# A change to a kernel

A Trainium2 kernel in Tile for eight cores. Each change is traced through the code before it is run; then its result is given, and at the end why.

## The inputs

From the reference program:

~~~python
D_MODEL = 2048
BATCH = 1
SEQ = 256
DEPTH = 1
SWA_Q_HEADS = 16
SWA_KV_HEADS = 2
SWA_HEAD_DIM = 64
SWA_WINDOW = 128
GDN_HEADS = 4
GDN_HEAD_DIM = 128
GDN_CONV = 4
GDN_CHUNK = 64
N_MEM = 256
XA_HEADS = 4
XA_HEAD_DIM = 128
D_FF = 4 * D_MODEL
N_BRANCH = 3
RMS_EPS = 1e-6
L2_EPS = 1e-6
SWA_Q_W = SWA_Q_HEADS * SWA_HEAD_DIM
SWA_KV_W = SWA_KV_HEADS * SWA_HEAD_DIM
GDN_W = GDN_HEADS * GDN_HEAD_DIM
XA_W = XA_HEADS * XA_HEAD_DIM
IN_SPLITS = (SWA_Q_W, SWA_KV_W, SWA_KV_W, 3 * GDN_W, GDN_HEADS, GDN_HEADS, GDN_W, XA_W, N_BRANCH * D_MODEL)
IN_WIDTH = sum(IN_SPLITS)
kernel_name = 'hybrid_swa_sink_gdn_memxattn_relu2_block'
_drawn_inputs = setup_float32
def setup_float32(seed: int = 0) -> dict:
    key = jax.random.key(0)
    ks = jax.random.split(key, 20)
    f32 = jnp.float32
    L, D = DEPTH, D_MODEL
    def nrm(k, shape, scale):
        return jax.random.normal(k, shape, f32) * scale
    x = nrm(ks[0], (BATCH, SEQ, D), 1.0)
    mem = nrm(ks[1], (BATCH, N_MEM, D), 1.0)
    g_mix = 1.0 + nrm(ks[2], (L, D), 0.02)
    w_in = nrm(ks[3], (L, D, IN_WIDTH), D ** -0.5)
    sinks = nrm(ks[4], (L, SWA_Q_HEADS), 0.5)
    conv_w = nrm(ks[5], (L, GDN_CONV, 3 * GDN_W), GDN_CONV ** -0.5)
    a_log = jnp.log(jax.random.uniform(ks[6], (L, GDN_HEADS), f32, 1.0, 16.0))
    dt = jnp.exp(jax.random.uniform(ks[7], (L, GDN_HEADS), f32, math.log(1e-3), math.log(1e-1)))
    dt_bias = dt + jnp.log(-jnp.expm1(-dt))
    gdn_norm_w = 1.0 + nrm(ks[8], (L, GDN_HEAD_DIM), 0.02)
    g_mem = 1.0 + nrm(ks[9], (L, D), 0.02)
    w_mem_kv = nrm(ks[10], (L, D, 2 * XA_W), D ** -0.5)
    w_swa_up = nrm(ks[11], (L, SWA_Q_W, D), SWA_Q_W ** -0.5)
    w_gdn_up = nrm(ks[12], (L, GDN_W, D), GDN_W ** -0.5)
    w_xa_up = nrm(ks[13], (L, XA_W, D), XA_W ** -0.5)
    w_out = nrm(ks[14], (L, D, D), D ** -0.5)
    g_mlp = 1.0 + nrm(ks[15], (L, D), 0.02)
    w_mlp_in = nrm(ks[16], (L, D, D_FF), D ** -0.5)
    w_mlp_out = nrm(ks[17], (L, D_FF, D), D_FF ** -0.5)
    g_final = 1.0 + nrm(ks[18], (D,), 0.02)
    return {'x': x, 'mem': mem, 'g_mix': g_mix, 'w_in': w_in, 'sinks': sinks, 'conv_w': conv_w,
            'a_log': a_log, 'dt_bias': dt_bias, 'gdn_norm_w': gdn_norm_w, 'g_mem': g_mem,
            'w_mem_kv': w_mem_kv, 'w_swa_up': w_swa_up, 'w_gdn_up': w_gdn_up, 'w_xa_up': w_xa_up,
            'w_out': w_out, 'g_mlp': g_mlp, 'w_mlp_in': w_mlp_in, 'w_mlp_out': w_mlp_out,
            'g_final': g_final}
def setup_float32(seed=0):
    import zlib
    import numpy as np
    out = dict(_drawn_inputs(seed))
    spreads = {}
    factors = {'g_mix': 4.746,
     'sinks': 200.0,
     'gdn_norm_w': 23.003,
     'g_mem': 36.314,
     'g_mlp': 13.191,
     'g_final': 22.861}
    for name, (base, spread) in spreads.items():
        noise = np.random.default_rng([zlib.crc32(name.encode()), seed]).standard_normal(out[name].shape)
        drawn = base * np.exp(spread * noise) if base else spread * noise
        out[name] = __import__('jax').numpy.asarray(drawn.astype(out[name].dtype))
    for name, factor in factors.items():
        out[name] = (out[name] * factor).astype(out[name].dtype)
    return out
def setup_inputs():
    return {k: jnp.asarray(v).astype(jnp.bfloat16) for k, v in setup_float32(0).items()}
~~~

## The kernel

This version passes the check below. Parts that the changes do not touch are left out, as marked.

~~~python
import numpy as np
import ml_dtypes
import concourse.bass as bass
from concourse import mybir
from concourse.kernels.custom_comms.mesh import tile_mesh_einops_device
BF = mybir.dt.bfloat16
F32 = mybir.dt.float32
F32R = mybir.dt.float32r
OP = mybir.AluOpType
AF = mybir.ActivationFunctionType
GROUPS = [list(range(8))]
EPS = 1e-6
# ... lines 13 to 16 left out
def _consts():
    i = np.arange(128)
    part, free = i[:, None], i[None, :]
    ident = (part == free)
# ... lines 21 to 28 left out
    return ident.astype(ml_dtypes.bfloat16), pack.astype(ml_dtypes.bfloat16)
def kernel(tc, ins, outs):
    nc = tc.nc
    V, S, T, G, Y = nc.vector, nc.scalar, nc.tensor, nc.gpsimd, nc.sync
    pid = nc.partition_id()
    j2, hh, g4, i4 = pid // 2, pid % 2, pid // 4, pid % 4
    ident_np, pack_np = _consts()
    ident_d = nc.inline_tensor(ident_np, name="ident_c")
    pack_d = nc.inline_tensor(pack_np, name="pack_c")
# ... lines 38 to 43 stand in the diff
        P0 = es.enter_context(tc.sbuf_pool(name="persist", bufs=1))
        PW = es.enter_context(tc.sbuf_pool(name="wide", bufs=NW))
        pt_cm = tc.sbuf_pool(name="temps", bufs=1)
        PT = pt_cm.__enter__()
        PS = es.enter_context(tc.psum_pool(name="psum", bufs=1))
        def ps_mm(shape, name):
            return PS.tile(shape, F32, name=name, tag="mm", bufs=4)
        def ps_g(shape, name, dt=F32):
            return PS.tile(shape, dt, name=name, tag="g", bufs=2)
        def ps_t(shape, name, dt=BF):
            return PS.tile(shape, dt, name=name, tag="t", bufs=2)
        def wide(name, dt=BF):
            n = 4096 if dt == BF else 2048
            return PW.tile([128, n], dt, name=name, tag="w8")
        def act(o, i, f, **kw):
            return S.activation(o, i, f, **kw)
        def stt(o, a, s, b, op0, op1, **kw):
            return V.scalar_tensor_tensor(o, a, s, b, op0, op1, **kw)
        def exchange(o, i, name, **kw):
            tile_mesh_einops_device(tc, o, i, replica_groups=GROUPS, stream=name, **kw)
        bulk_q = []
        def bulk(o, i):
            d = Y.dma_start(out=o, in_=i)
            if len(bulk_q) >= DEPTH:
                tc.add_manual_dep(d.ins, bulk_q[-DEPTH].ins.name, DEP, reason="bounded loads in flight")
            bulk_q.append(d)
            return d
        def pk(n, w=128):
            return pack[:, 128 * n:128 * n + w]
# ... lines 73 to 97 stand in the diff
        Y.dma_start(out=pack[:], in_=pack_d[:, :])
        mt_w = wide("mt")
        mt = [mt_w[:, 2048 * h:2048 * h + 2048] for h in range(2)]
        for h in range(2):
# ... lines 102 to 108 stand in the diff
        bulk(wsq, w_in[:, :, bass.ds(pid * 128, 128)])
        bulk(wskv[:, :, 0:64], w_in[:, :, bass.ds(1024 + g4 * 64, 64)])
        bulk(wskv[:, :, 64:128], w_in[:, :, bass.ds(1152 + g4 * 64, 64)])
        xo = P0.tile([128, 2, 256], BF, name="xo")
        for h in range(2):
            G.dma_start(out=xo[:, h], in_=ins["x"][0, 128 * h:128 * h + 128, bass.ds(pid * 256, 256)])
        sinkb = P0.tile([128, 2], BF, name="sinkb")
        G.dma_start(out=sinkb[:], in_=ins["sinks"][0:1, bass.ds(pid * 2, 2)].broadcast_to([128, 2]))
        onesf = P0.tile([128, 128], F32, name="onesf")
        G.memset(onesf[:], 1.0)
        onesr = P0.tile([128, 128], F32R, name="onesr")
        G.tensor_copy(onesr[:], onesf[:])
        identf = P0.tile([128, 128], F32, name="identf")
# ... lines 122 to 128 left out
        epsc = P0.tile([128, 2], F32, name="epsc")
        V.memset(epsc[:, 0:1], EPS)
        V.memset(epsc[:, 1:2], 4 * EPS)
        hmask = P0.tile([128, 2], F32, name="hmask")
        V.memset(hmask[:], 0.0)
        V.memset(hmask[:, bass.ds(hh, 1)], 1.0)
        ss = P0.tile([128, 4], F32, name="ss")
        rs = P0.tile([128, 4], F32, name="rs")
        ssm = P0.tile([128, 4], F32, name="ssm")
        kvr = wide("kvr", F32)[:].rearrange("p (r f) -> p r f", r=8)
        junk, junk2 = [kvr.rearrange("p r f -> p (r f)")[:, 1024 * i:1024 * i + 1024].bitcast(BF) for i in range(2)]
        def rstd(o, i, n):
            act(o, i, AF.Ln, scale=1.0 / n, bias=epsc[:, 0:1])
            act(o, o, AF.Exp, scale=-0.5)
        rbc = P0.tile([128, 2, 256], F32, name="rbc")
        vec = P0.tile([128, 48], F32, name="vec")
        xg = wide("xg")[:].rearrange("p (k n) -> p k n", k=16)
        xr = [wide(f"xr{q}", F32R)[:].rearrange("p (k n) -> p k n", k=8) for q in range(2)]
        gs = PT.tile([128, 8, 132], BF, name="gs")
        G.memset(gs[:], 0.0)
        def rowbcast(which, scale):
            p = ps_t([128, 2, 128], f"prb{which}", F32)
            d = P0.tile([128, 2, 128], F32R, name=f"diag{which}")
            for h in range(2):
# ... lines 153 to 158 stand in the diff
            V.memset(warm[:], 0.0)
            pwarm = ps_g([128, 512], "pwarm")
# ... lines 161 to 168 stand in the diff
            xtp = []
            for h in range(2):
                for q in range(2):
                    p = PS.tile([128, 8, 128], BF, name=f"xtp{h}{q}", tag="mm", bufs=4)
                    for k in range(8):
# ... lines 174 to 180 stand in the diff
                    for k in range(8 * q, 8 * q + 8):
                        last_pg = T.matmul(pg[hl][:], wg[:, k, 128 * hl:128 * hl + 128], xg[:, k], start=k == 0, stop=k == 15)
            rowbcast(0, rs[:, 0:2])
            for hl in range(2):
                V.tensor_tensor(gs[:, 2 * hl, 3:131], pg[hl][:, 0:128], rbc[:, 0, 0:128], OP.mult)
                V.tensor_tensor(gs[:, 2 * hl + 1, 0:131], pg[hl][:, 125:256], rbc[:, 0, 125:256], OP.mult)
            last_dve = V.tensor_copy(gs[:, 4:8], gs[:, 0:4])
            vps2 = ps_t([128, 48], "vps2", BF)
# ... lines 189 to 204 stand in the diff
        ab = PT.tile([128, 2], F32, name="ab")
# ... lines 206 to 234 stand in the diff
        act(sc[:, 3:4], sc[:, 2:3], AF.Ln, bias=1.0)
        act(sc[:, 4:5], adf[:, 0:1], AF.Exp)
        stt(sc[:, 5:6], sc[:, 0:1], 0.0, sc[:, 3:4], OP.max, OP.add)
        stt(sc[:, 6:7], sc[:, 5:6], -1.0, sc[:, 4:5], OP.mult, OP.mult)
        act(sc[:, 7:8], ab[:, 1:2], AF.Exp, scale=-1.0)
        act(sc[:, 7:8], sc[:, 7:8], AF.Ln, bias=1.0)
        act(sc[:, 8:9], sc[:, 7:8], AF.Exp, scale=-1.0)
# ... lines 242 to 259 left out
        G.tensor_tensor(dTm[:], dT[:], upf[:], OP.mult)
        D4 = PT.tile([128, 4, 128], F32, name="D4")
        V.tensor_scalar(d1[:], d1[:], beta, None, OP.mult)
        G.tensor_tensor(dT[:], dT[:], row[:, 128:256], OP.mult)
        G.tensor_tensor(D4[:, 0], d1[:], pk(1), OP.mult)
        G.tensor_tensor(D4[:, 1], dT[:], pk(2), OP.mult)
        G.tensor_tensor(D4[:, 2], d1[:], pk(3), OP.mult)
        G.tensor_tensor(D4[:, 3], d1[:], pk(4), OP.mult)
        e1r = PT.tile([128, 128], F32, name="e1r")
        act(e1r[:], row[:, 0:128], AF.Exp)
        act(sc[:, 9:10], gc, AF.Exp)
# ... lines 271 to 295 stand in the diff
            V.tensor_tensor(Q1[:], f32(Q[:]), pq2[:, 0:2], OP.add)
# ... lines 297 to 308 stand in the diff
        S.copy(A2[:], ps1[:])
# ... lines 310 to 319 stand in the diff
        T.transpose(pkv[:, 0], s2[:, 2], identf[:])
        T.transpose(pkv[:, 1], f32(kh), identf[:])
        uwr = PT.tile([128, 2, 128], F32R, name="uwr")
        V.tensor_scalar(uwr[:, 0], pkv[:, 0], beta, None, OP.mult)
        V.tensor_scalar(uwr[:, 1], pkv[:, 1], sc[:, 10:11], None, OP.mult)
        kdec = PT.tile([128, 128], F32R, name="kdec")
        V.tensor_scalar(kdec[:], pkv[:, 1], sc[:, 13:14], None, OP.mult)
        qd = PT.tile([128, 128], F32, name="qd")
        stt(qd[:], f32(qh), DSC, e1r[:], OP.mult, OP.mult)
        ps5 = ps_g([128, 4, 128], "ps5")
        T.matmul(ps5[:, 2], AB[:, 1], AB[:, 0], start=True, stop=True)
# ... lines 331 to 451 stand in the diff
        S.copy(kd[:], pkd[:])
        pvt = ps_t([128, 2, 128], "pvt")
        for t in range(2):
# ... lines 455 to 465 stand in the diff
            stt(sm[:, a, 0:128], pw[:, 0:128], 0.125, mask[:, 128:256], OP.mult, OP.add)
# ... lines 467 to 474 stand in the diff
        V.tensor_tensor(wst[:, 3], skf, wst[:, 1], OP.subtract)
        act(wst[:, 3], wst[:, 3], AF.Exp)
        sp = sm
        for n in range(2):
            c = slice(0, 128) if n == 0 else slice(128, 384)
            for a in range(2):
                i = 2 * n + a
                act(sp[:, a, c], sm[:, a, c], AF.Exp, bias=wst[:, 2, i:i + 1], accum_out=wst[:, 4, i:i + 1])
        V.tensor_tensor(wst[:, 5], wst[:, 3], wst[:, 4], OP.add)
        V.reciprocal(wst[:, 5], wst[:, 5])
        spn = PT.tile([128, 2, 384], BF, name="spn")
        for n in range(2):
            c = slice(0, 128) if n == 0 else slice(128, 384)
# ... lines 488 to 516 stand in the diff
        xst = PT.tile([128, 4], F32, name="xst")
        V.tensor_reduce(xst[:, 0:1], psx[:], mybir.AxisListType.X, OP.max)
        V.tensor_scalar(xst[:, 1:2], xst[:, 0:1], -XS, None, OP.mult)
        xp = PT.tile([128, 256], F32, name="xp")
        act(xp[:], psx[:], AF.Exp, scale=XS, bias=xst[:, 1:2], accum_out=xst[:, 2:3])
# ... lines 522 to 538 stand in the diff
            for m in range(2):
                T.transpose(p[:, m], xo[:, h, 128 * m:128 * m + 128], ident[:])
            S.copy(xres[:, h], p[:])
        wmi = [wide(f"wmi{c}")[:].rearrange("p (k n) -> p k n", k=16) for c in range(4)]
        def load_wmi(piece, after):
            c, e = piece // 2, piece % 2
            d = bulk(wmi[c][:, 8 * e:8 * e + 8], kv("w_mlp_in")[:, 8 * e:8 * e + 8, bass.ds(pid * 1024 + 256 * c, 256)])
            tc.add_manual_dep(d.ins, after.ins.name, DEP, reason="between exchanges")
        load_wmi(0, sin_op)
        wmo = []
# ... lines 549 to 603 stand in the diff
            for m in range(2):
                for r in range(16):
                    mo = T.matmul(p[:, m], wout[:, r, 128 * m:128 * m + 128], gm[h][:, r // 2, r % 2], start=r == 0, stop=r == 15)
            if h == 0:
                load_wmi(3, mo)
            V.tensor_tensor(ht[:], p[:], xres[:, h], OP.add)
            V.tensor_tensor(hs[:], ht[:], vec[:, 45:47].unsqueeze(2).broadcast_to([128, 2, 128]), OP.mult)
            t = PL.tile([128, 8, 2, 128], BF, name=f"g3{h}")
            exchange(t[:].rearrange("p r m f -> p r (m f)"), hs[:].rearrange("p m f -> p (m f)"), f"h{h}",
# ... lines 613 to 618 stand in the diff
                p = ps_mm([128, 2, 128], f"pmi{h}{c}")
                for e in range(2):
                    for k in range(16):
                        mi = T.matmul(p[:, e], wmi[c][:, k, 128 * e:128 * e + 128], g3[h][:, k // 2, k % 2],
                                      start=k == 0, stop=k == 15)
                        if c + h + e + k == 0:
                            for piece in range(4, 8):
                                load_wmi(piece, mi)
                            for cc in range(4):
                                for f in range(2):
                                    bulk(wmo[cc][:, 4 * f:4 * f + 4], wmo_d[:, 4 * f:4 * f + 4, 512 * cc:512 * cc + 512])
# ... lines 630 to 686 left out
~~~

## The check

Each version is built for the chip and then run in the instruction-level simulator with its race detector on. The run must end, and the outputs must be finite and agree with the reference within bounds. A version can fail by a data race, a semaphore race, a deadlock, NaN or inf, wrong values, a read of memory that it has not written, or a refusal by the build. The simulator fills memory that was never written with NaN and refuses most reads of bytes that still belong to an earlier tile. Tile gives a tile its slot at its first write; tiles of one tag take their slots in the order in which the code first writes them, while other ready work may be reordered; a deadlock over slots is found when the kernel is built. The race detector takes semaphore waits and drains, with what follows from them, as order. Queue order serves between TensorE's matmuls and transposes, except in the row-tile case below; on another engine it does not order a compute instruction's write after an earlier compute instruction's read, whatever the distance. It also counts as data races, when nothing orders them, two engines on one PSUM bank and 32-partition quadrant, reads included; two matmuls from different row tiles of one tiling mode into one bank and quadrant; and two Pool instructions in which different Q7 cores both read or both write the same 16 partitions, the cores being counted from each operand's start partition. A wait on an engine's compute instruction covers its earlier compute instructions. Most reads of SBUF or PSUM bytes last written under another tensor's name are refused, padding included.

## Change 1, to the kernel above

~~~diff
--- before.py
+++ after.py
@@ -38,6 +38,7 @@
     w_in = ins["w_in"][0].rearrange("(k p) n -> p k n", p=128)
     out = outs[0][0]
     from contextlib import ExitStack
+    from collections import deque
     DEP = mybir.DependencyInfo(mybir.DependencyClass.Sync, mybir.DependencyReason.DATA)
     es = ExitStack()
     with es:
@@ -73,25 +74,26 @@
         ident = P0.tile([128, 128], BF, name="ident")
         xt_w = wide("xt")
         xt = [xt_w[:, 2048 * h:2048 * h + 2048] for h in range(2)]
-        vrow = P0.tile([32, 128], BF, name="vrow")
+        vrow = P0.tile([16, 128], BF, name="vrow")
         vrow2 = P0.tile([16, 128], BF, name="vrow2")
         Y.dma_start(out=xt[0], in_=ins["x"][0, 0:128])
         S.dma_start(out=vrow[0:16], in_=ins["g_mix"][0].rearrange("(k p) -> k p", p=128))
         S.dma_start(out=ident[:], in_=ident_d[:, :])
         Y.dma_start(out=xt[1], in_=ins["x"][0, 128:256])
-        S.dma_start(out=vrow[16:32], in_=ins["g_mem"][0].rearrange("(k p) -> k p", p=128))
         wg = wide("wg")[:].rearrange("p (k n) -> p k n", k=16)
         gcol = 1280 + i4 * 512 + g4 * 256 + ((i4 + 1) // 4) * 8
         for c in range(2):
             bulk(wg[:, 8 * c:8 * c + 8], w_in[:, 8 * c:8 * c + 8, bass.ds(gcol, 256)])
+        S.preload_act_table_set("natural_log_exp_and_others")
         for m in range(3):
-            S.dma_start(out=vrow2[4 * m:4 * m + 4], in_=ins["conv_w"][0, :, bass.ds(512 * m + j2 * 128, 128)])
-        S.dma_start(out=vrow2[12:13], in_=ins["gdn_norm_w"][0:1])
-        S.dma_start(out=vrow2[13:15], in_=ins["g_mlp"][0, bass.ds(pid * 256, 256)].rearrange("(k p) -> k p", p=128))
-        S.preload_act_table_set("natural_log_exp_and_others")
+            G.dma_start(out=vrow2[4 * m:4 * m + 4], in_=ins["conv_w"][0, :, bass.ds(512 * m + j2 * 128, 128)])
+        G.dma_start(out=vrow2[12:13], in_=ins["gdn_norm_w"][0:1])
+        G.dma_start(out=vrow2[13:15], in_=ins["g_mlp"][0, bass.ds(pid * 256, 256)].rearrange("(k p) -> k p", p=128))
         adt = P0.tile([128, 2], BF, name="adt")
         G.dma_start(out=adt[:, 0:1], in_=ins["a_log"][0:1, bass.ds(j2, 1)].broadcast_to([128, 1]))
         G.dma_start(out=adt[:, 1:2], in_=ins["dt_bias"][0:1, bass.ds(j2, 1)].broadcast_to([128, 1]))
+        gmem = P0.tile([128, 16], BF, name="gmem")
+        G.dma_start(out=gmem[:], in_=ins["g_mem"][0].rearrange("(p k) -> p k", k=16))
         wab = P0.tile([128, 16, 8], BF, name="wab")
         Y.dma_start(out=wab[:], in_=w_in[:, :, 2816:2824])
         pack = P0.tile([128, 7 * 128 + 256], BF, name="pack")
@@ -102,7 +104,7 @@
             bulk(mt[h], ins["mem"][0, 128 * h:128 * h + 128])
         wx = wide("wx")[:].rearrange("p (a k n) -> p a k n", a=2, k=16)
         wkv8, wqc = wx[:, 0], wx[:, 1]
-        bulk(wkv8, ins["w_mem_kv"][0].rearrange("(k p) n -> p k n", p=128))
+        bulk(wkv8, ins["w_mem_kv"][0].rearrange("(p k) n -> p k n", k=16))
         bulk(wqc, w_in[:, :, bass.ds(3336 + j2 * 128, 128)])
         ws = wide("ws")[:].rearrange("p (a k n) -> p a k n", a=2, k=16)
         wsq, wskv = ws[:, 0], ws[:, 1]
@@ -153,6 +155,10 @@
                 V.tensor_scalar(d[:, h], identf[:], scale[:, h:h + 1], None, OP.mult)
                 T.matmul(p[:, h], onesr[:], d[:, h], start=True, stop=True)
             V.tensor_copy(rbc[:, which], p[:].rearrange("p h f -> p (h f)"))
+        mt_t = {}
+        wkvf = wide("wkvf", F32R)[:].rearrange("p (k n) -> p k n", k=16)
+        wqcf = wide("wqcf", F32R)[:].rearrange("p (k n) -> p k n", k=16)
+        mr = [wide(f"mr{q}", F32R)[:].rearrange("p (k n) -> p k n", k=8) for q in range(2)]
         ET = mybir.EngineType
         with tc.manual_schedule(engines={ET.PE, ET.DVE, ET.Activation}):
             warm = P0.tile([128, 512], BF, name="warm")
@@ -161,8 +167,8 @@
             for n in range(8):
                 T.matmul(pwarm[:], warm[:, 0:128], warm[:], start=True, stop=True)
             vps = ps_t([128, 48], "vps", BF)
-            T.transpose(vps[:, 0:32], vrow[:], ident[0:32, 0:32])
-            V.tensor_copy(vec[:, 0:32], vps[:, 0:32])
+            T.transpose(vps[:, 0:16], vrow[:], ident[0:16, 0:16])
+            V.tensor_copy(vec[:, 0:16], vps[:, 0:16])
             act(junk, xt[0], AF.Square, accum_out=ss[:, 0:1])
             act(junk, xt[1], AF.Square, accum_out=ss[:, 1:2])
             rstd(rs[:, 0:2], ss[:, 0:2], 2048)
@@ -174,7 +180,7 @@
                         T.transpose(p[:, k], xt[h][:, 128 * (8 * q + k):128 * (8 * q + k) + 128], ident[:])
                     V.tensor_tensor(xg[:, 8 * q:8 * q + 8, 128 * h:128 * h + 128], p[:],
                                     vec[:, 8 * q:8 * q + 8].unsqueeze(2).broadcast_to([128, 8, 128]), OP.mult)
-                    S.copy(xr[q][:, :, 128 * h:128 * h + 128], p[:])
+                    last_act = S.copy(xr[q][:, :, 128 * h:128 * h + 128], p[:])
             pg = [ps_g([128, 256], f"pg{hl}") for hl in range(2)]
             for q in range(2):
                 for hl in range(2):
@@ -189,16 +195,68 @@
             last_pe = T.transpose(vps2[:, 0:15], vrow2[0:15], ident[0:15, 0:15])
             V.tensor_copy(vec[:, 32:47], vps2[:, 0:15])
         dg = PT.tile([128, 12, 128], BF, name="dg")
-        for c in range(12):
-            V.tensor_scalar(dg[:, c], ident[:], vec[:, 32 + c:33 + c], None, OP.mult)
+        with tc.issue_after(last_dve.ins):
+            for c in range(12):
+                V.tensor_scalar(dg[:, c], ident[:], vec[:, 32 + c:33 + c], None, OP.mult)
         gr = PT.tile([128, 8, 132], BF, name="gr")
         exchange(gr[:], gs[:], "a2a", rearrange="R p S f -> S p R f")
-        qk4 = PT.tile([128, 4, 132], BF, name="qk4")
-        V.tensor_copy(qk4[:], gr[:, bass.ds(g4 * 4, 4)])
+        pool_anchor = [x for x in nc.cur_bb.bb.instructions if x.engine == ET.Pool][-1]
+        with tc.issue_after(pool_anchor):
+            for wd, wsrc, gv in ((wkvf, wkv8, gmem), (wqcf, wqc, vec)):
+                for c in range(4):
+                    G.tensor_tensor(wd[:, 4 * c:4 * c + 4], wsrc[:, 4 * c:4 * c + 4],
+                                    gv[:, 4 * c:4 * c + 4].unsqueeze(2).broadcast_to([128, 4, 128]), OP.mult)
+        with tc.issue_after(last_dve.ins):
+            adf = PT.tile([128, 2], F32, name="adf")
+            V.tensor_copy(adf[:], adt[:])
+            sk4 = PT.tile([128, 2, 2], F32, name="sk4")
+            V.tensor_copy(sk4[:], sinkb[:].unsqueeze(1).broadcast_to([128, 2, 2]))
+            for c in range(2):
+                stt(junk2[:, 0:1024], mt[1][:, 1024 * c:1024 * c + 1024], 1.0, mt[1][:, 1024 * c:1024 * c + 1024], OP.mult, OP.mult,
+                    accum_out=ssm[:, 2 + c:3 + c])
+        with tc.issue_after(last_act.ins):
+            for c in range(2):
+                act(junk[:, 0:1024], mt[0][:, 1024 * c:1024 * c + 1024], AF.Square, accum_out=ssm[:, c:c + 1])
+        V.tensor_tensor(ss[:, 2:4], ssm[:, 0:4:2], ssm[:, 1:4:2], OP.add)
+        rstd(rs[:, 2:4], ss[:, 2:4], 2048)
+        wgate = []
+        for b in range(3):
+            wt = wide(f"wgate{b}")[:].rearrange("p (k n) -> p k n", k=16)
+            for c in range(2):
+                bulk(wt[:, 8 * c:8 * c + 8], w_in[:, 8 * c:8 * c + 8, bass.ds(3848 + 2048 * b + pid * 256, 256)])
+            wgate.append(wt)
+        wup = wide("wup")[:].rearrange("p (k n) -> p k n", k=16)
+        kv = lambda n: ins[n][0].rearrange("(k p) n -> p k n", p=128)
+        bulk(wup[:, 0:8], kv("w_swa_up")[:, :, bass.ds(pid * 256, 256)])
+        bulk(wup[:, 12:16], kv("w_xa_up")[:, :, bass.ds(pid * 256, 256)])
+        bulk(wup[:, 8:12], kv("w_gdn_up")[:, :, bass.ds(pid * 256, 256)])
+        wout = wide("wout")[:].rearrange("p (k n) -> p k n", k=16)
+        for c in range(2):
+            bulk(wout[:, 8 * c:8 * c + 8], kv("w_out")[:, 8 * c:8 * c + 8, bass.ds(pid * 256, 256)])
+        queue = deque()
+        def fill(n):
+            while n > 0 and queue:
+                queue.popleft()()
+                n -= 1
+        def fill_all():
+            fill(len(queue))
+        def later(mms, done):
+            for n, (o, a, b, st, sp_) in enumerate(mms):
+                def go(o=o, a=a, b=b, st=st, sp_=sp_, last=n == len(mms) - 1):
+                    T.matmul(o, a, b, start=st, stop=sp_)
+                    if last:
+                        done()
+                queue.append(go)
+        order = tc.manual_schedule(engines={ET.PE})
+        order.__enter__()
         pab = ps_t([128, 2, 8], "pab", F32)
         for h in range(2):
             for k in range(16):
-                T.matmul(pab[:, h], xg[:, k, 128 * h:128 * h + 128], wab[:, k], start=k == 0, stop=k == 15)
+                if h + k == 0:
+                    with tc.issue_after(last_pe.ins):
+                        T.matmul(pab[:, h], xg[:, k, 128 * h:128 * h + 128], wab[:, k], start=True, stop=False)
+                else:
+                    T.matmul(pab[:, h], xg[:, k, 128 * h:128 * h + 128], wab[:, k], start=k == 0, stop=k == 15)
         abs_ = PT.tile([128, 2, 8], F32, name="abs_")
         for h in range(2):
             V.tensor_scalar(abs_[:, h], pab[:, h], rs[:, h:h + 1], None, OP.mult)
@@ -206,29 +264,20 @@
         abf = abs_[:].rearrange("p h c -> p (h c)")
         V.tensor_copy(ab[:, 0:1], abf[:, bass.ds(hh * 8 + j2, 1)])
         V.tensor_copy(ab[:, 1:2], abf[:, bass.ds(hh * 8 + j2 + 4, 1)])
-        cv = ps_g([128, 3, 128], "cv")
-        for m in range(3):
-            for t in range(4):
-                T.matmul(cv[:, m], dg[:, 4 * m + t], qk4[:, m, t:t + 128], start=t == 0, stop=t == 3)
-        th = PT.tile([128, 3, 128], F32, name="th")
-        act(th[:], cv[:], AF.Exp, scale=-1.0)
-        act(th[:], th[:], AF.Ln, bias=1.0)
-        act(th[:], th[:], AF.Exp, scale=-1.0)
-        s2 = PT.tile([128, 3, 128], F32, name="s2")
-        V.tensor_tensor(s2[:], th[:], cv[:], OP.mult)
-        sq = PT.tile([128, 2, 128], F32R, name="sq")
-        act(sq[:], s2[:, 0:2], AF.Square)
-        pss = ps_g([128, 2, 128], "pss")
-        T.matmul(pss[:], onesr[:], sq[:], start=True, stop=True)
-        rn = PT.tile([128, 2, 128], F32, name="rn")
-        act(rn[:], pss[:], AF.Ln, bias=epsc[:, 0:1])
-        act(rn[:], rn[:], AF.Exp, scale=-0.5)
-        qkh = PT.tile([128, 2, 128], F32R, name="qkh")
-        V.tensor_tensor(qkh[:], s2[:, 0:2], rn[:], OP.mult)
-        qh, kh = qkh[:, 0], qkh[:, 1]
+        for q in range(2):
+            for h in range(2):
+                p = PS.tile([128, 8, 128], BF, name=f"mtp{h}{q}", tag="mm", bufs=4)
+                for k in range(8):
+                    T.transpose(p[:, k], mt[h][:, 8 * q + k::16], ident[:])
+                for e in range(2):
+                    o, a = mr[q][:, 4 * e:4 * e + 4, 128 * h:128 * h + 128], p[:, 4 * e:4 * e + 4]
+                    if e:
+                        S.copy(o, a)
+                    else:
+                        V.tensor_copy(o, a)
+        qk4 = PT.tile([128, 4, 132], BF, name="qk4")
+        V.tensor_copy(qk4[:], gr[:, bass.ds(g4 * 4, 4)])
         sc = PT.tile([128, 16], F32, name="sc")
-        adf = PT.tile([128, 2], F32, name="adf")
-        V.tensor_copy(adf[:], adt[:])
         V.tensor_tensor(sc[:, 0:1], ab[:, 0:1], adf[:, 1:2], OP.add)
         stt(sc[:, 1:2], sc[:, 0:1], -1.0, sc[:, 0:1], OP.mult, OP.min)
         act(sc[:, 2:3], sc[:, 1:2], AF.Exp)
@@ -271,25 +320,62 @@
         V.tensor_tensor(sc[:, 10:11], sc[:, 9:10], beta, OP.mult)
         V.tensor_scalar(sc[:, 12:13], gc, row[:, 127:128], None, OP.subtract)
         act(sc[:, 13:14], sc[:, 12:13], AF.Exp, scale=-1.0)
+        cv = ps_g([128, 3, 128], "cv")
+        for m in range(3):
+            for t in range(4):
+                T.matmul(cv[:, m], dg[:, 4 * m + t], qk4[:, m, t:t + 128], start=t == 0, stop=t == 3)
+        th = PT.tile([128, 3, 128], F32, name="th")
+        act(th[:], cv[:], AF.Exp, scale=-1.0)
+        act(th[:], th[:], AF.Ln, bias=1.0)
+        act(th[:], th[:], AF.Exp, scale=-1.0)
+        s2 = PT.tile([128, 3, 128], F32, name="s2")
+        V.tensor_tensor(s2[:], th[:], cv[:], OP.mult)
+        sq = PT.tile([128, 2, 128], F32R, name="sq")
+        act(sq[:], s2[:, 0:2], AF.Square)
+        rowbcast(1, rs[:, 2:4])
+        pmk = ps_mm([128, 256], "pmk")
+        kvs = PT.tile([128, 256], F32, name="kvs")
+        qc = PT.tile([128, 128], F32, name="qc")
+        def kv_done():
+            V.tensor_tensor(kvs[:], pmk[:], rbc[:, 1], OP.mult)
+            exchange(kvr, kvs[:], "kv", repeat="R p f -> S p R f")
+        later([(pmk[:], wkvf[:, k], mr[k // 8][:, k % 8], k == 0, k == 15) for k in range(16)], kv_done)
+        pqc = ps_mm([128, 128], "pqc")
+        def qc_done():
+            V.tensor_tensor(qc[:], pqc[:], rbc[:, 0, bass.ds(hh * 128, 128)], OP.mult)
+        later([(pqc[:], wqcf[:, k], xr[k // 8][:, k % 8, bass.ds(hh * 128, 128)], k == 0, k == 15) for k in range(16)], qc_done)
+        qT = PT.tile([128, 256], BF, name="qT")
+        kvT = PT.tile([128, 256], BF, name="kvT")
+        pq = ps_mm([128, 256], "pq")
+        pkvs = ps_mm([128, 256], "pkvs")
+        later([(pq[:], wsq[:, k], xg[:, k], k == 0, k == 15) for k in range(16)],
+              lambda: V.tensor_tensor(qT[:], pq[:], rbc[:, 0], OP.mult))
+        later([(pkvs[:], wskv[:, k], xg[:, k], k == 0, k == 15) for k in range(16)],
+              lambda: V.tensor_tensor(kvT[:], pkvs[:], rbc[:, 0], OP.mult))
+        pss = ps_g([128, 2, 128], "pss")
+        T.matmul(pss[:], onesr[:], sq[:], start=True, stop=True)
+        fill(6)
+        rn = PT.tile([128, 2, 128], F32, name="rn")
+        act(rn[:], pss[:], AF.Ln, bias=epsc[:, 0:1])
+        act(rn[:], rn[:], AF.Exp, scale=-0.5)
+        qkh = PT.tile([128, 2, 128], F32R, name="qkh")
+        V.tensor_tensor(qkh[:], s2[:, 0:2], rn[:], OP.mult)
+        qh, kh = qkh[:, 0], qkh[:, 1]
         DSC = 128.0 ** -0.5
         pkk = ps_g([128, 2, 128], "pkk")
         T.matmul(pkk[:], kh, qkh[:], start=True, stop=True)
-        zt = PT.tile([128, 128], F32, name="zt")
-        act(zt[:], qk4[:, 3, 3:131], AF.Exp, scale=-1.0)
-        act(zt[:], zt[:], AF.Ln, bias=1.0)
-        act(zt[:], zt[:], AF.Exp, scale=-1.0)
-        zs = PT.tile([128, 128], F32, name="zs")
-        stt(zs[:], qk4[:, 3, 3:131], vec[:, 44:45], zt[:], OP.mult, OP.mult)
+        fill(4)
         L4 = PT.tile([128, 4, 128], F32R, name="L4")
         kk = pkk[:, 1].unsqueeze(1).broadcast_to([128, 2, 128])
         V.tensor_tensor(L4[:, 0:2], kk, D4[:, 0:2], OP.mult)
         def f32(t):
             return t.bitcast(F32)
-        def double(n, A, B, Q):
+        def double(n, A, Q, nf):
             pq2 = ps_g([128, 3, 128], f"dq{n}")
             T.matmul(pq2[:, 2], A[:, 0], A[:, 1], start=True, stop=True)
             T.matmul(pq2[:, 0], A[:, 1], Q[:, 0], start=True, stop=True)
             T.matmul(pq2[:, 1], Q[:, 0], A[:, 1], start=True, stop=True)
+            fill(nf)
             b4 = PT.tile([128, 128], F32R, name=f"b4{n}")
             S.copy(b4[:], pq2[:, 2])
             Q1 = PT.tile([128, 2, 128], F32R, name=f"q1{n}")
@@ -297,12 +383,14 @@
             pq4 = ps_g([128, 2, 128], f"dr{n}")
             T.matmul(pq4[:, 0], b4[:], Q1[:, 0], start=True, stop=True)
             T.matmul(pq4[:, 1], Q1[:, 0], b4[:], start=True, stop=True)
+            fill(nf)
             Q2 = PT.tile([128, 2, 128], F32R, name=f"q2{n}")
             V.tensor_tensor(Q2[:], f32(Q1[:]), pq4[:], OP.add)
             return Q2
         ps1 = ps_g([128, 2, 128], "ps1")
         T.matmul(ps1[:, 0], L4[:, 1], L4[:, 0], start=True, stop=True)
         T.matmul(ps1[:, 1], L4[:, 0], L4[:, 1], start=True, stop=True)
+        fill(4)
         Q0 = PT.tile([128, 2, 128], F32R, name="Q0")
         V.tensor_tensor(Q0[:], identf[:].unsqueeze(1).broadcast_to([128, 2, 128]), f32(L4[:, 0:2]), OP.subtract)
         A2 = PT.tile([128, 2, 128], F32R, name="A2")
@@ -310,10 +398,11 @@
         V.tensor_tensor(L4[:, 2:4], kk, D4[:, 2:4], OP.mult)
         qkt = PT.tile([128, 128], F32R, name="qkt")
         stt(qkt[:], pkk[:, 0], DSC, dTm[:], OP.mult, OP.mult)
-        X8 = double(0, A2, None, Q0)
+        X8 = double(0, A2, Q0, 5)
         ps4 = ps_g([128, 2, 128], "ps4")
         T.matmul(ps4[:, 0], X8[:, 1], L4[:, 2], start=True, stop=True)
         ps4_mm = T.matmul(ps4[:, 1], L4[:, 2], X8[:, 1], start=True, stop=True)
+        fill(4)
         AB = PT.tile([128, 2, 128], F32R, name="AB")
         S.copy(AB[:], ps4[:])
         pkv = ps_t([128, 2, 128], "pkv", F32)
@@ -331,121 +420,60 @@
         T.matmul(ps5[:, 3], AB[:, 0], AB[:, 1], start=True, stop=True)
         T.matmul(ps5[:, 0], AB[:, 1], X8[:, 0], start=True, stop=True)
         T.matmul(ps5[:, 1], X8[:, 0], AB[:, 1], start=True, stop=True)
+        fill(5)
         A2b = PT.tile([128, 2, 128], F32R, name="A2b")
         S.copy(A2b[:], ps5[:, 2:4])
         Q0b = PT.tile([128, 2, 128], F32R, name="Q0b")
         V.tensor_tensor(Q0b[:], f32(X8[:]), ps5[:, 0:2], OP.subtract)
-        X = double(1, A2b, None, Q0b)
+        X = double(1, A2b, Q0b, 5)
         ps8 = ps_g([128, 3, 128], "ps8")
         T.matmul(ps8[:, 0], L4[:, 3], X[:, 1], start=True, stop=True)
         T.matmul(ps8[:, 1:3], X[:, 1], uwr[:], start=True, stop=True)
+        fill(6)
         PTt = PT.tile([128, 128], F32R, name="PTt")
         S.copy(PTt[:], ps8[:, 0])
         w0 = PT.tile([128, 2, 128], F32R, name="w0")
         V.tensor_copy(w0[:], ps8[:, 1:3])
         ps9 = ps_g([128, 2, 128], "ps9")
         T.matmul(ps9[:], PTt[:], w0[:], start=True, stop=True)
+        fill(6)
         uw = PT.tile([128, 2, 128], F32R, name="uw")
         V.tensor_tensor(uw[:], f32(w0[:]), ps9[:], OP.subtract)
+        zt = PT.tile([128, 128], F32, name="zt")
+        act(zt[:], qk4[:, 3, 3:131], AF.Exp, scale=-1.0)
+        act(zt[:], zt[:], AF.Ln, bias=1.0)
+        act(zt[:], zt[:], AF.Exp, scale=-1.0)
+        zs = PT.tile([128, 128], F32, name="zs")
+        stt(zs[:], qk4[:, 3, 3:131], vec[:, 44:45], zt[:], OP.mult, OP.mult)
+        fill_all()
         psl = ps_g([128, 128], "psl")
-        psl_mm = T.matmul(psl[:], kdec[:], uw[:, 0], start=True, stop=True)
+        T.matmul(psl[:], kdec[:], uw[:, 0], start=True, stop=True)
         ssend = PT.tile([128, 128], BF, name="ssend")
         V.tensor_copy(ssend[:], psl[:])
         srecv = PT.tile([128, 8, 128], BF, name="srecv")
         exchange(srecv[:], ssend[:], "state", repeat="R p f -> S p R f")
-        def gdn_out(po, o, n):
+        def out_start(po, n):
             osq = PT.tile([128, 128], F32R, name=f"osq{n}")
             act(osq[:], po[:], AF.Square)
             oz = PT.tile([128, 128], F32, name=f"oz{n}")
             V.tensor_tensor(oz[:], po[:], zs[:], OP.mult)
+            return osq, oz
+        def out_end(osq, oz, n):
             pos = ps_g([128, 128], f"pos{n}")
             T.matmul(pos[:], onesr[:], osq[:], start=True, stop=True)
             orr = PT.tile([128, 128], F32, name=f"orr{n}")
             rstd(orr[:], pos[:], 128)
-            V.tensor_tensor(o[:], oz[:], orr[:], OP.mult)
+            V.tensor_tensor(sb[n][:], oz[:], orr[:], OP.mult)
+            exchange(gb[n][:], sb[n][:], f"gdn{n}", repeat="R p f -> S p R f")
         gb = [P0.tile([128, 8, 128], BF, name=f"gb{h}") for h in range(2)]
         sb = [PT.tile([128, 128], BF, name=f"sb{h}") for h in range(2)]
         po0 = ps_g([128, 128], "po0")
         T.matmul(po0[:], uw[:, 0], qkt[:], start=True, stop=True)
-        gdn_out(po0, sb[0], 0)
-        exchange(gb[0][:], sb[0][:], "gdn0", repeat="R p f -> S p R f")
+        o0 = out_start(po0, 0)
         pqw = ps_g([128, 128], "pqw")
         T.matmul(pqw[:], uw[:, 1], qkt[:], start=True, stop=True)
         zz = PT.tile([128, 128], F32R, name="zz")
         V.tensor_tensor(zz[:], qd[:], pqw[:], OP.subtract)
-        sin = PT.tile([128, 128], F32R, name="sin")
-        sin_op = V.tensor_scalar(sin[:], srecv[:].rearrange("p r f -> p (r f)")[:, bass.ds(j2 * 256, 128)], hmask[:, 1:2], None, OP.mult)
-        po = ps_g([128, 128], "po")
-        T.matmul(po[:], uw[:, 0], qkt[:], start=True, stop=False)
-        T.matmul(po[:], sin[:], zz[:], start=False, stop=True)
-        gdn_out(po, sb[1], 1)
-        exchange(gb[1][:], sb[1][:], "gdn1", repeat="R p f -> S p R f")
-        with tc.issue_after(last_dve.ins):
-            for c in range(2):
-                stt(junk2[:, 0:1024], mt[1][:, 1024 * c:1024 * c + 1024], 1.0, mt[1][:, 1024 * c:1024 * c + 1024], OP.mult, OP.mult,
-                    accum_out=ssm[:, 2 + c:3 + c])
-        for c in range(2):
-            act(junk[:, 0:1024], mt[0][:, 1024 * c:1024 * c + 1024], AF.Square, accum_out=ssm[:, c:c + 1])
-        V.tensor_tensor(ss[:, 2:4], ssm[:, 0:4:2], ssm[:, 1:4:2], OP.add)
-        rstd(rs[:, 2:4], ss[:, 2:4], 2048)
-        rowbcast(1, rs[:, 2:4])
-        wkvf = wide("wkvf", F32R)[:].rearrange("p (k n) -> p k n", k=16)
-        wqcf = wide("wqcf", F32R)[:].rearrange("p (k n) -> p k n", k=16)
-        for wd, wsrc, v0 in ((wkvf, wkv8, 16), (wqcf, wqc, 0)):
-            for c in range(4):
-                G.tensor_tensor(wd[:, 4 * c:4 * c + 4], wsrc[:, 4 * c:4 * c + 4],
-                                vec[:, v0 + 4 * c:v0 + 4 * c + 4].unsqueeze(2).broadcast_to([128, 4, 128]), OP.mult)
-        mr = [wide(f"mr{q}", F32R)[:].rearrange("p (k n) -> p k n", k=8) for q in range(2)]
-        with tc.issue_after(last_pe.ins):
-            for q in range(2):
-                for h in range(2):
-                    p = PS.tile([128, 8, 128], BF, name=f"mtp{h}{q}", tag="mm", bufs=4)
-                    for k in range(8):
-                        T.transpose(p[:, k], mt[h][:, 128 * (8 * q + k):128 * (8 * q + k) + 128], ident[:])
-                    for e in range(2):
-                        o, a = mr[q][:, 4 * e:4 * e + 4, 128 * h:128 * h + 128], p[:, 4 * e:4 * e + 4]
-                        if e:
-                            S.copy(o, a)
-                        else:
-                            V.tensor_copy(o, a)
-            pmk = ps_mm([128, 256], "pmk")
-            for k in range(16):
-                T.matmul(pmk[:], wkvf[:, k], mr[k // 8][:, k % 8], start=k == 0, stop=k == 15)
-        kvs = PT.tile([128, 256], F32, name="kvs")
-        V.tensor_tensor(kvs[:], pmk[:], rbc[:, 1], OP.mult)
-        exchange(kvr, kvs[:], "kv", repeat="R p f -> S p R f")
-        pqc = ps_mm([128, 128], "pqc")
-        with tc.issue_after(last_pe.ins):
-            for k in range(16):
-                T.matmul(pqc[:], wqcf[:, k], xr[k // 8][:, k % 8, bass.ds(hh * 128, 128)], start=k == 0, stop=k == 15)
-        qc = PT.tile([128, 128], F32, name="qc")
-        V.tensor_tensor(qc[:], pqc[:], rbc[:, 0, bass.ds(hh * 128, 128)], OP.mult)
-        wgate = []
-        for b in range(3):
-            wt = wide(f"wgate{b}")[:].rearrange("p (k n) -> p k n", k=16)
-            for c in range(2):
-                bulk(wt[:, 8 * c:8 * c + 8], w_in[:, 8 * c:8 * c + 8, bass.ds(3848 + 2048 * b + pid * 256, 256)])
-            wgate.append(wt)
-        wup = wide("wup")[:].rearrange("p (k n) -> p k n", k=16)
-        kv = lambda n: ins[n][0].rearrange("(k p) n -> p k n", p=128)
-        bulk(wup[:, 0:8], kv("w_swa_up")[:, :, bass.ds(pid * 256, 256)])
-        bulk(wup[:, 12:16], kv("w_xa_up")[:, :, bass.ds(pid * 256, 256)])
-        bulk(wup[:, 8:12], kv("w_gdn_up")[:, :, bass.ds(pid * 256, 256)])
-        wout = wide("wout")[:].rearrange("p (k n) -> p k n", k=16)
-        for c in range(2):
-            bulk(wout[:, 8 * c:8 * c + 8], kv("w_out")[:, 8 * c:8 * c + 8, bass.ds(pid * 256, 256)])
-        sa = PT.tile([128, 384], BF, name="sa")
-        with tc.issue_after(ps4_mm.ins):
-            pq = ps_mm([128, 256], "pq")
-            for k in range(16):
-                T.matmul(pq[:], wsq[:, k], xg[:, k], start=k == 0, stop=k == 15)
-            qT = PT.tile([128, 256], BF, name="qT")
-            V.tensor_tensor(qT[:], pq[:], rbc[:, 0], OP.mult)
-            pkvs = ps_mm([128, 256], "pkvs")
-            for k in range(16):
-                T.matmul(pkvs[:], wskv[:, k], xg[:, k], start=k == 0, stop=k == 15)
-        kvT = PT.tile([128, 256], BF, name="kvT")
-        V.tensor_tensor(kvT[:], pkvs[:], rbc[:, 0], OP.mult)
         pkd = ps_mm([128, 256], "pkd")
         T.matmul(pkd[:], pack[0:64, 6 * 128:7 * 128], kvT[0:64], start=True, stop=True)
         kd = PT.tile([128, 256], BF, name="kd")
@@ -455,11 +483,25 @@
             T.transpose(pvt[:, t], kvT[:, 128 * t:128 * t + 128], ident[:])
         vt = PT.tile([128, 2, 64], BF, name="vt")
         S.copy(vt[:], pvt[:, :, 64:128])
+        out_end(*o0, 0)
+        tg = P0.tile([128, 2, 3, 2, 128], BF, name="tg")
+        def gate(h, b):
+            tk = slice(128 * h, 128 * h + 128)
+            p = ps_mm([128, 2, 128], f"pgt{h}{b}")
+            def done():
+                gt = P0.tile([128, 2, 128], F32, name=f"gt{h}{b}", tag="gt", bufs=2)
+                V.tensor_tensor(gt[:], p[:], rbc[:, 0, tk].unsqueeze(1).broadcast_to([128, 2, 128]), OP.mult)
+                V.tensor_scalar(gt[:], gt[:], -80.0, None, OP.max)
+                act(gt[:], gt[:], AF.Exp, scale=-1.0)
+                act(gt[:], gt[:], AF.Ln, bias=1.0)
+                act(tg[:, h, b], gt[:], AF.Exp, scale=-1.0)
+            later([(p[:, m], wgate[b][:, k, 128 * m:128 * m + 128], xg[:, k, tk], k == 0, k == 15)
+                   for m in range(2) for k in range(16)], done)
         mask = pack[:, 7 * 128:7 * 128 + 256]
         sm = PT.tile([128, 2, 384], F32, name="sm")
         for a in range(2):
             r = slice(64 * a, 64 * a + 64)
-            pw = ps_mm([128, 384], f"pw{a}")
+            pw = ps_t([128, 384], f"pw{a}", F32)
             T.matmul(pw[:, 128:384], qT[r, 128:256], kd[r, :], start=True, stop=True)
             T.matmul(pw[:, 0:128], qT[r, 0:128], kd[r, 0:128], start=True, stop=True)
             stt(sm[:, a, 128:384], pw[:, 128:384], 0.125, mask, OP.mult, OP.add)
@@ -467,8 +509,6 @@
         wst = PT.tile([128, 6, 4], F32, name="wst")
         V.tensor_reduce(wst[:, 0, 0:2], sm[:, :, 0:128], mybir.AxisListType.X, OP.max)
         V.tensor_reduce(wst[:, 0, 2:4], sm[:, :, 128:384], mybir.AxisListType.X, OP.max)
-        sk4 = PT.tile([128, 2, 2], F32, name="sk4")
-        V.tensor_copy(sk4[:], sinkb[:].unsqueeze(1).broadcast_to([128, 2, 2]))
         skf = sk4[:].rearrange("p a b -> p (a b)")
         V.tensor_tensor(wst[:, 1], wst[:, 0], skf, OP.max)
         V.tensor_scalar(wst[:, 2], wst[:, 1], -1.0, None, OP.mult)
@@ -488,29 +528,11 @@
             for a in range(2):
                 i = 2 * n + a
                 V.tensor_scalar(spn[:, a, c], sp[:, a, c], wst[:, 5, i:i + 1], None, OP.mult)
-        pst = ps_t([128, 6, 128], "pst")
-        for a in range(2):
-            for t in range(3):
-                T.transpose(pst[:, 3 * a + t], spn[:, a, 128 * t:128 * t + 128], ident[:])
-        spt = PT.tile([128, 6, 128], BF, name="spt")
-        S.copy(spt[:], pst[:])
-        pso = ps_mm([128, 256], "pso")
-        for a in range(2):
-            r = slice(64 * a, 64 * a + 64)
-            T.matmul(pso[r, 0:128], vt[:, 0], spt[:, 3 * a], start=True, stop=True)
-            T.matmul(pso[r, 128:256], vt[:, 0], spt[:, 3 * a + 1], start=True, stop=False)
-            T.matmul(pso[r, 128:256], vt[:, 1], spt[:, 3 * a + 2], start=False, stop=True)
-        S.copy(sa[:, 0:256], pso[:])
         kvrf = kvr.rearrange("p r f -> p (r f)")
         mk = PT.tile([128, 256], F32, name="mk")
         V.tensor_copy(mk[:], kvrf[:, bass.ds(j2 * 256, 256)])
         mvT = PT.tile([128, 256], F32, name="mvT")
         V.tensor_copy(mvT[:], kvrf[:, bass.ds(j2 * 256 + 1024, 256)])
-        pmv = ps_t([128, 2, 128], "pmv", F32)
-        for t in range(2):
-            T.transpose(pmv[:, t], mvT[:, 128 * t:128 * t + 128], identf[:])
-        mv = PT.tile([128, 2, 128], BF, name="mv")
-        S.copy(mv[:], pmv[:])
         psx = ps_mm([128, 256], "psx")
         T.matmul(psx[:], qc[:], mk[:], start=True, stop=True)
         XS = 128.0 ** -0.5
@@ -522,17 +544,49 @@
         V.reciprocal(xst[:, 3:4], xst[:, 2:3])
         xpn = PT.tile([128, 256], BF, name="xpn")
         V.tensor_scalar(xpn[:], xp[:], xst[:, 3:4], None, OP.mult)
+        pmv = ps_t([128, 2, 128], "pmv", F32)
+        for t in range(2):
+            T.transpose(pmv[:, t], mvT[:, 128 * t:128 * t + 128], identf[:])
+        mv = PT.tile([128, 2, 128], BF, name="mv")
+        S.copy(mv[:], pmv[:])
+        for b in range(3):
+            gate(0, b)
+        fill(40)
+        sin = PT.tile([128, 128], F32R, name="sin")
+        sin_op = V.tensor_scalar(sin[:], srecv[:].rearrange("p r f -> p (r f)")[:, bass.ds(j2 * 256, 128)], hmask[:, 1:2], None, OP.mult)
+        po = ps_g([128, 128], "po")
+        T.matmul(po[:], uw[:, 0], qkt[:], start=True, stop=False)
+        T.matmul(po[:], sin[:], zz[:], start=False, stop=True)
+        o1 = out_start(po, 1)
+        fill(12)
+        out_end(*o1, 1)
+        pst = ps_t([128, 6, 128], "pst")
+        for a in range(2):
+            for t in range(3):
+                T.transpose(pst[:, 3 * a + t], spn[:, a, 128 * t:128 * t + 128], ident[:])
+        spt = PT.tile([128, 6, 128], BF, name="spt")
+        S.copy(spt[:], pst[:])
         pxt = ps_t([128, 2, 128], "pxt")
         for t in range(2):
             T.transpose(pxt[:, t], xpn[:, 128 * t:128 * t + 128], ident[:])
         xpt = PT.tile([128, 2, 128], BF, name="xpt")
-        S.copy(xpt[:], pxt[:])
-        pxo = ps_mm([128, 128], "pxo")
+        V.tensor_copy(xpt[:], pxt[:])
+        fill(10)
+        sa = PT.tile([128, 384], BF, name="sa")
+        pxo = ps_t([128, 128], "pxo", F32)
         for t in range(2):
             T.matmul(pxo[:], mv[:, t], xpt[:, t], start=t == 0, stop=t == 1)
         S.copy(sa[:, 256:384], pxo[:])
+        pso = ps_t([128, 256], "pso", F32)
+        for a in range(2):
+            r = slice(64 * a, 64 * a + 64)
+            T.matmul(pso[r, 0:128], vt[:, 0], spt[:, 3 * a], start=True, stop=True)
+            T.matmul(pso[r, 128:256], vt[:, 0], spt[:, 3 * a + 1], start=True, stop=False)
+            T.matmul(pso[r, 128:256], vt[:, 1], spt[:, 3 * a + 2], start=False, stop=True)
+        V.tensor_copy(sa[:, 0:256], pso[:])
         ga = wide("ga")[:, 0:3072].rearrange("p (r f) -> p r f", r=8)
         exchange(ga, sa[:], "attn", repeat="R p f -> S p R f")
+        fill_all()
         xres = P0.tile([128, 2, 2, 128], F32, name="xres")
         for h in range(2):
             p = ps_t([128, 2, 128], f"pxr{h}")
@@ -549,55 +603,43 @@
         for c in range(4):
             wmo.append(wide(f"wmo{c}")[:].rearrange("p (k n) -> p k n", k=8))
         wmo_d = ins["w_mlp_out"][0, bass.ds(pid * 1024, 1024)].rearrange("(k p) n -> p k n", p=128)
-        tg = P0.tile([128, 2, 3, 2, 128], BF, name="tg")
-        def gates(h):
-            tk = slice(128 * h, 128 * h + 128)
-            for b in range(3):
-                p = ps_mm([128, 2, 128], f"pgt{h}{b}")
-                for m in range(2):
-                    for k in range(16):
-                        T.matmul(p[:, m], wgate[b][:, k, 128 * m:128 * m + 128], xg[:, k, tk], start=k == 0, stop=k == 15)
-                gt = P0.tile([128, 2, 128], F32, name=f"gt{h}{b}", tag="gt", bufs=2)
-                V.tensor_tensor(gt[:], p[:], rbc[:, 0, tk].unsqueeze(1).broadcast_to([128, 2, 128]), OP.mult)
-                V.tensor_scalar(gt[:], gt[:], -80.0, None, OP.max)
-                act(gt[:], gt[:], AF.Exp, scale=-1.0)
-                act(gt[:], gt[:], AF.Ln, bias=1.0)
-                act(tg[:, h, b], gt[:], AF.Exp, scale=-1.0)
         gm, hT, g3, rsend, hres = [], [], [], [], []
         pt_cm.__exit__(None, None, None)
         PL = es.enter_context(tc.sbuf_pool(name="late", bufs=1, reuse_waits="tile"))
-        for h in range(2):
+        for b in range(3):
+            gate(1, b)
+        def up(h):
             tk = slice(128 * h, 128 * h + 128)
-            with tc.issue_after(psl_mm.ins):
-                gates(h)
             ms = PL.tile([128, 2, 128], BF, name=f"ms{h}")
             pa = ps_mm([128, 2, 128], f"pua{h}")
-            pc = ps_mm([128, 2, 128], f"puc{h}")
+            pc = ps_t([128, 2, 128], f"puc{h}", F32)
+            pb = ps_g([128, 2, 128], f"pub{h}")
+            for m in range(2):
+                c = slice(128 * m, 128 * m + 128)
+                for k in range(4):
+                    mb = T.matmul(pb[:, m], wup[:, 8 + k, c], gb[h][:, 2 * k + h], start=k == 0, stop=k == 3)
+            tb = PL.tile([128, 2, 128], F32, name=f"tb{h}")
+            V.tensor_tensor(tb[:], tg[:, h, 1], pb[:], OP.mult)
+            for m in range(2):
+                c = slice(128 * m, 128 * m + 128)
+                for k in range(4):
+                    T.matmul(pc[:, m], wup[:, 12 + k, c], ga[:, 2 * k + h, 256:384], start=k == 0, stop=k == 3)
+            tcx = PL.tile([128, 2, 128], F32, name=f"tcx{h}")
+            V.tensor_tensor(tcx[:], tg[:, h, 2], pc[:], OP.mult)
+            V.tensor_tensor(tb[:], tb[:], tcx[:], OP.add)
             for m in range(2):
                 c = slice(128 * m, 128 * m + 128)
                 for k in range(8):
                     T.matmul(pa[:, m], wup[:, k, c], ga[:, k, tk], start=k == 0, stop=k == 7)
-                for k in range(4):
-                    T.matmul(pc[:, m], wup[:, 12 + k, c], ga[:, 2 * k + h, 256:384], start=k == 0, stop=k == 3)
             ta = PL.tile([128, 2, 128], F32, name=f"ta{h}")
             V.tensor_tensor(ta[:], tg[:, h, 0], pa[:], OP.mult)
-            tcx = PL.tile([128, 2, 128], F32, name=f"tcx{h}")
-            V.tensor_tensor(tcx[:], tg[:, h, 2], pc[:], OP.mult)
-            V.tensor_tensor(ta[:], ta[:], tcx[:], OP.add)
-            pb = ps_mm([128, 2, 128], f"pub{h}")
-            for m in range(2):
-                c = slice(128 * m, 128 * m + 128)
-                for k in range(4):
-                    mb = T.matmul(pb[:, m], wup[:, 8 + k, c], gb[h][:, 2 * k + h], start=k == 0, stop=k == 3)
-            load_wmi(1 + h, mb)
-            tb = PL.tile([128, 2, 128], F32, name=f"tb{h}")
-            V.tensor_tensor(tb[:], tg[:, h, 1], pb[:], OP.mult)
             V.tensor_tensor(ms[:], tb[:], ta[:], OP.add)
             t = PL.tile([128, 8, 2, 128], BF, name=f"gm{h}")
             exchange(t[:].rearrange("p r m f -> p r (m f)"), ms[:].rearrange("p m f -> p (m f)"), f"mrg{h}",
                      repeat="R p f -> S p R f")
             gm.append(t)
-        for h in range(2):
+            load_wmi(1 + h, mb)
+        def proj(h):
             ht = PL.tile([128, 2, 128], F32, name=f"hT{h}")
             hs = PL.tile([128, 2, 128], BF, name=f"hs{h}")
             p = ps_mm([128, 2, 128], f"pwo{h}")
@@ -613,6 +655,13 @@
                      repeat="R p f -> S p R f")
             g3.append(t)
             hT.append(ht)
+        fill(48)
+        up(0)
+        fill_all()
+        up(1)
+        proj(0)
+        proj(1)
+        order.__exit__(None, None, None)
         rT = [wide(f"rT{h}")[:, 0:1024].rearrange("p (k n) -> p k n", k=8) for h in range(2)]
         for c in range(4):
             for h in range(2):
~~~

### Trace

1. The hunks in order:
   - `deque` is imported.
   - `vrow` shrinks to 16 rows. `vrow2` loads move from S to G. `gmem` [128,16] is new.
   - `w_mem_kv` is loaded as `(p k)`.
   - `wkvf`, `wqcf`, `mr` (tag w8) are declared earlier. `vec[:, 16:32]` is no longer written. `last_act` is named.
   - Memory statistics, Pool scalings and the `wgate`/`wup`/`wout` loads move up. `fill`/`later` and a PE-only manual order are added.
   - `pab` and the `mtp` transposes (now strided) come early. `cv` to `sq` move down. `rowbcast(1)`, `pmk`, `pqc`, `pq`, `pkvs` are queued.
   - `double` gains fills. `zt` moves. `gdn_out` is split.
   - `pw`, `pxo`, `pso`, `puc` move to tag t, and `pub` to g. Gates are queued. `up`/`proj` replace the last loops.

2. Does the new K order agree among all three operands? `gmem[p,k]` is g_mem[16p+k], and `wkv8[p,k]` is row 16p+k. `mt[h][:, 8 * q + k::16]` for q=0,k=0 takes columns 0,16,...,2032, which is 128 of them. For q=1,k=7 it takes 15,...,2047, again 128. Partition p of the transposed block is therefore column 16p+8q+k, stored at `mr[q][:, k]`. The matmul pairs `wkvf[:, k]` with `mr[k // 8][:, k % 8]`, so k=9 uses q=1,k=1, column 16p+9. All agree. `wqcf` still uses `(k p)` with `vec[:, 0:16]` and `xr`, also consistent.

3. Does anything still read `vec[:, 16:32]`? The printed readers are 0:16 (`xg`, `wqcf`), 32+c for `dg`, 44 for `zs`, and 45:47 for `hs`. Row 12 of `vrow2` becomes column 44, and rows 13 and 14 become 45 and 46. `vrow[:]` has 16 written rows and `ident[0:16, 0:16]` fits. `vrow2[0:15]` is fully written by the three G loads (12+1+2 rows).

4. Statistics: ACT writes `ssm` 0,1 from `mt[0]` and DVE writes 2,3 from `mt[1]`. The sum takes {0,2}+{1,3}, giving rows h=0 and h=1. `junk` and `junk2` are separate halves of `kvr`, and the exchange into `kvr` is a tracked later write. Tile orders it after both.

5. Queue closures. `go` binds o,a,b,st,sp_,last by default arguments, and `done` is per `later` call. Items: 4×16=64. Fills before `fill_all()`: 6+4+4, two of 5 in the first `double`, 4, 5, two of 5 in the second, then 6 and 6: 55. `fill_all` drains 9. `kvs`, `qc`, `qT`, `kvT` are thus traced before `pkd`, `pw` and `psx` read them. Gates(0): 96 items, 40+12+10=62, then 34 in `fill_all`, so `tg[:,0]` is complete before `up(0)`. Gates(1): 48, then the rest before `up(1)`. No read precedes its traced write.

6. Accumulation: do interleaved groups share a bank? Each queued group has its own mm tile, and tiles occupy a bank each. Within a gate tile m=0 finishes k=15 before m=1 starts. `pab` at h=0,k=0 has start=True, and h=1,k=0 takes the else branch with start=True. The Trainium skill's PSUM page says `first_mm` clears a whole bank's bits on the written quadrants, which harms only two open groups. None are open together in one bank.

7. PSUM slots with PE in code order. Tag mm, 4 slots, as printed up to the gates: `xtp`×4, `mtp`×4, `pmk`,`pqc`,`pq`,`pkvs`,`pkd`,`psx`, gates. The `mtp` transposes need the `xtp` readers only, which need no later PE work. `pmk` needs `mtp00` copied. `pkd` needs a slot freed by a reader of `pmk`,`pqc`,`pq` or `pkvs`, all already traced. During the gates, `pgt11` and `pua0` coexist in 4 slots. Tag g: `cv`,`pss`,`pkk`,`ps1`, then `dq0` needs a slot: `ps1` is freed by the `A2` copy, and `pkk` by `qkt` and `L4[:, 2:4]`, none of which needs `dq0`. Later `po0`,`pqw`,`pos0`,`po`,`pos1` each wait on DVE/ACT readers whose inputs precede them. Tag t: `pw0`,`pw1`,`pmv`,`pst`,`pxt`,`pxo`,`pso`: `pst` needs a reader of `pw1`, `pxo` that of `pxt`. No backward wait. Sizes: [128,384] fp32 is 1536 B, within 2 KiB.

8. Row tiles: `pw0` uses rows 0:64, `pw1` rows 64:128. Could they hit one bank? While both live they have two slots. If `pw1` reused `pw0`'s slot, it would wait for the DVE reads of `pw0`, which follow its matmuls. `pso` uses two column tiles in disjoint quadrants. No conflict follows.

9. Wide slots: is there a cycle? Code order of first writes: `xt`,`wg`,`mt`,`wx`,`ws`,`kvr`,`xg`,`xr0`,`xr1`,`wkvf`,`wqcf` (11, in some order), then `wgate`×3,`wup`,`wout` (16), and only then `mr0`,`mr1` (18), as their copies come after the loads. Before `mr` is written, these can be freed: `xt`, `wg`, `mt` (its 32 transposes fill exactly four mm slots without needing `mr`), and `wx` (Pool scaling only). `ws` waits for `pq`/`pkvs`, behind `pmk`, which needs `mr`. So at least 14 slots are needed. `NW` is on a left-out line. At 8 KiB each, 14 slots are 112 KiB, which is plausible in the Trainium skill's roughly 208 KiB usable, beside rough tallies of 25 KiB persistent and 60 KiB temporary. The printed lines show no cycle, but this remains a risk.

10. Manual order elsewhere: `rowbcast(1)` waits on `rs[:, 2:4]`, from `mt` statistics, no PE input. `psx` waits on the kv exchange, whose send `kvs` precedes it. `po` waits on `sin` from the state exchange, sent from `psl`. All cores issue the same sequence, so the exchanges match by stream. The Pool scalings sit behind the last a2a Pool instruction; they need `gmem`, `vec`, `wx`, none downstream of themselves.

11. Lifetimes: `pt_cm.__exit__` comes after `fill_all`, so no queued closure touches PT later; gate tiles are in P0. `load_wmi(1 + h, mb)` uses `mb` from the same call, and `sin_op` exists before `load_wmi(0, sin_op)`. `out_end` uses `sb`,`gb`, both defined before its call.

12. Operand legality: Pool reads SBUF only (`wkv8`, `gmem`, `vec`). `V.tensor_copy` from `pxt` and `pso` writes SBUF. The strided transpose input is a free-dimension step of 16, with partitions from dim 0. `up` reads `gb`, `ga` with the same indices as before. New storage is `gmem`, 32 B of data.

13. Weighing: the riskiest new arrangement is `mr` taking slots behind five prefetched weight tiles. It closes as far as shown because `mt`, `wx`, `xt`, `wg` free without `mr`. The riskiest new value path is the strided memory layout, closed by the line `mt[h][:, 8 * q + k::16]`. A pass is forecast, with deadlock as the leading alternative.

Verdict before the run: it passes the check (chance of passing: 73 in 100).

### Result

The version passed the check.

## Why change 1 passed

A near version read memory that it had not written, or went out of bounds:

~~~text
concourse.bass_interp.WorkerFailure: Worker process crashed during simulation: 1 (exit code 1), 3 (exit code 1), 4 (exit code 1), 5 (exit code 1), 6 (exit code 1), 7 (exit code 1), 8 (exit code 1)
Worker 1 raised RuntimeError: Attempt to read data for sbuf tensor ssm_174 (id: 30) accessed memory that's partially uninitialized
(The other workers' errors are in this exception's `raised`, and on stderr.)
~~~

From that version to this one:

~~~diff
--- before.py
+++ after.py
@@ -215,9 +215,9 @@
                 stt(junk2[:, 0:1024], mt[1][:, 1024 * c:1024 * c + 1024], 1.0, mt[1][:, 1024 * c:1024 * c + 1024], OP.mult, OP.mult,
                     accum_out=ssm[:, 2 + c:3 + c])
-            V.tensor_tensor(ss[:, 2:4], ssm[:, 0:4:2], ssm[:, 1:4:2], OP.add)
         with tc.issue_after(last_act.ins):
             for c in range(2):
                 act(junk[:, 0:1024], mt[0][:, 1024 * c:1024 * c + 1024], AF.Square, accum_out=ssm[:, c:c + 1])
-            rstd(rs[:, 2:4], ss[:, 2:4], 2048)
+        V.tensor_tensor(ss[:, 2:4], ssm[:, 0:4:2], ssm[:, 1:4:2], OP.add)
+        rstd(rs[:, 2:4], ss[:, 2:4], 2048)
         wgate = []
         for b in range(3):
~~~

The easiest place to break was the memory statistics, which moved up and are split, as they were before the change, between two engines. DVE fills columns 2 and 3 of `ssm` from `mt[1]`. ACT fills columns 0 and 1 with `accum_out=ssm[:, c:c + 1]`. Then `V.tensor_tensor(ss[:, 2:4], ssm[:, 0:4:2], ssm[:, 1:4:2], OP.add)` reads all four.

The deciding rule is that Tile takes a read's dependency from accesses traced before it; a later write becomes one that must follow the read. Here the sum and `rstd(rs[:, 2:4], ss[:, 2:4], 2048)` stand after both blocks, so the read waits for the DVE and the ACT writes. `issue_after` only places instructions behind an anchor on their own engine and makes no value available.

In the near version the sum stood inside the DVE block, before the `act` loop was traced. Columns 0 and 1 then had no earlier writer, and nothing held the sum for ACT. The message, "sbuf tensor ssm_174" "partially uninitialized", fits two columns written and two not. It does not name the instruction, but the sum is the only instruction in the printed code that reads `ssm`. The kernel before the change had the same protection: its sum followed both loops.

On a chip. No chip run of this version is shown, and a pass in the simulator leaves that open.

The trace in hindsight. The closest step is 4: it names the writers of all four `ssm` columns and pairs them rightly, but never states that the sum is traced after the ACT loop, which is what decides the near version.

Step 3 is false in "the three G loads (12+1+2 rows)": the loop issues three DMAs and two more follow, five in all; the 15 rows are right. Step 1 is false in listing `rowbcast(1)` among what is queued: `rowbcast(1, rs[:, 2:4])` is called directly, and of that list only the matmul groups of `pmk`, `pqc`, `pq` and `pkvs` go through `later`.

Step 9 rested on `NW`, which is left out, and on rough space tallies. The pass settles that the build found room and no slot cycle. It also settles, for the simulator, the strided K order of step 2 and the queue order of steps 5 and 7.

To carry over. When a reduction over a small statistics tile is moved and its columns are filled by loops on different engines, check that every filling loop stands before the read in code order; an `issue_after` block does not supply that order.
